# A change to a kernel

A Trainium2 kernel in raw Bass. Each change is traced through the code before it is run; then its result is given, and at the end why.

## The inputs

From the reference program:

~~~python
D_MODEL = 1024
BATCH = 1
SEQ = 512
DEPTH = 1
DEC_BATCH = 8
DEC_SEQ = 8
PAST_LEN = 4096
PAGE_SIZE = 128
HEAD_DIM = 64
N_HEADS_A = 8
WIDTH_A = N_HEADS_A * HEAD_DIM
MOBA_BLOCK = 256
MOBA_TOPK = 3
Q_CHUNK = 128
N_HEADS_B = 8
WIDTH_B = N_HEADS_B * HEAD_DIM
D_DECAY_LORA = 64
D_AAA_LORA = 64
D_GATE_LORA = 128
RWKV_PROJ = 3 * WIDTH_B + D_DECAY_LORA + D_AAA_LORA + D_GATE_LORA
PROJ_W = 3 * WIDTH_A + RWKV_PROJ + 2 * D_MODEL
D_FF = 2816
CONV_W = 3
RMS_EPS = 1e-6
GN_EPS = 64e-5
SPLIT_IN = (WIDTH_A, 2 * WIDTH_A, 3 * WIDTH_A, 3 * WIDTH_A + RWKV_PROJ)
SPLIT_B = (WIDTH_B, 2 * WIDTH_B, 3 * WIDTH_B, 3 * WIDTH_B + D_DECAY_LORA, 3 * WIDTH_B + D_DECAY_LORA + D_AAA_LORA)
kernel_name = 'hybrid_moba_rwkv7_convffn_step'
~~~

The reference program's inputs, by name, type and shape:

~~~text
x_prompt: float32 [1, 512, 1024]
x_sample: float32 [8, 8, 1024]
cache_k: float32 [1, 320, 128, 8, 64]
cache_v: float32 [1, 320, 128, 8, 64]
page_table: int32 [8, 32]
state_wkv: float32 [1, 8, 8, 64, 64]
state_tshift: float32 [1, 8, 1792]
state_conv: float32 [1, 8, 2, 5632]
ln1_g: float32 [1, 1024]
w_in: float32 [1, 1024, 5376]
w_br_a: float32 [1, 512, 1024]
mu: float32 [1, 1792]
w0: float32 [1, 512]
w2: float32 [1, 64, 512]
a0: float32 [1, 512]
a2: float32 [1, 64, 512]
g2: float32 [1, 128, 512]
k_k: float32 [1, 512]
k_a: float32 [1, 512]
r_k: float32 [1, 8, 64]
lnx_g: float32 [1, 512]
lnx_b: float32 [1, 512]
w_br_b: float32 [1, 512, 1024]
w_o: float32 [1, 1024, 1024]
ln2_g: float32 [1, 1024]
w_up: float32 [1, 1024, 5632]
conv_w: float32 [1, 3, 5632]
conv_b: float32 [1, 5632]
w_down: float32 [1, 2816, 1024]
lnf_g: float32 [1024]
~~~

## The kernel

This version passes the check below. Parts that the changes do not touch are left out, as marked.

~~~python
from contextlib import ExitStack
import numpy as np
import concourse.bass as bass
from concourse import mybir
F32 = mybir.dt.float32
F32R = mybir.dt.float32r
I32 = mybir.dt.int32
ALU = mybir.AluOpType
ACT = mybir.ActivationFunctionType
AX = mybir.AxisListType
P = 128
D = 1024
KT = D // P
SEQ = 512
DB, DT = 8, 8
NS = DB * DT
T = SEQ + NS
HALF = T // 2
HD = 64
HP = 4
WA = 512
NPB = 1792 // P
NG = D // P
# ... lines 24 to 30 left out
PAIRS = DB // 2
PER = NBLK + 1
STEPS = PAIRS * PER
# ... lines 34 to 37 left out
SAMPLE_POS = 7
CHUNK_STAGES = 17
# ... lines 40 to 44 left out
C = 64
NCH = SEQ // C
# ... lines 47 to 56 left out
W_GATE = 26
W_OUT = W_GATE + 3 * NG
# ... lines 59 to 68 left out
CV = {}
# ... lines 70 to 120 left out
class Line:
    def __init__(self, eng, sem, base=0):
        self.eng, self.sem, self.base, self.n = eng, sem, base, 0
    def did(self, ins):
        ins.then_inc(self.sem, 1)
        self.n += 1
        return ins
    def settle(self):
        self.eng.wait_ge(self.sem, self.base + self.n)
# ... lines 130 to 160 left out
def layout():
# ... lines 162 to 164 left out
    for i in range(STEPS):
        for part in range(4):
            now += ((5, 2)[i % PER == 0], 0, (12, 4)[i % PER == 0] + (12, 3)[(i + 1) % PER == 0], 0)[part]
            for _ in range(1 + part % 2):
                k = a // 3 % 4 + 1
                if part % 2 and a < 3 * UNITS and (i, part) not in unit_at and unit_free <= now + 5 and 48 * a <= 3 * UNITS * (i + 1):
# ... lines 171 to 175 left out
                    unit_at[i, part] = a
# ... lines 177 to 179 left out
                elif n < STAGES and (i, part) not in chunk_at and chunk_free <= now + (5 if last_unit is None else 8) and now + weight_of(n)[0] / 2 <= 40 + 16.5 * (4 * i + part + 1):
                    if n >= SAMPLE_POS * CHUNK_STAGES + 8 and (last_unit is None or i < last_unit + 4):
# ... lines 182 to 185 left out
                    chunk_at[i, part] = n
                    n += 1
    assert n == STAGES and a == 3 * UNITS, (n, a)
    return chunk_at, unit_at
CHUNK_AT, UNIT_AT = layout()
LAST_UNIT = max(i for i, part in UNIT_AT)
SAMPLE_END = max(i for (i, part), n in CHUNK_AT.items() if n < SAMPLE_POS * CHUNK_STAGES + SAMPLE_STAGES)
# ... lines 193 to 210 stand in the diff
          yT, kT_out, v_out, vs_out, wkvp, tsh_out, conv_out, wkvs):
    ctx = ExitStack()
    with ctx:
        with nc.sbuf_tensor("below_ptab", [P, ARENA], F32), nc.sbuf_tensor("ptab", [1, DB * NPG], I32) as ptab:
            pass
        placed = [0]
        def view(at, *shape, dtype=F32):
            placed[0] += 1
            n = int(np.prod(shape))
            assert at + n <= ARENA and at % ALIGN == 0, (at, n)
            with ExitStack() as scope:
                if at:
                    scope.enter_context(nc.sbuf_tensor(f"before{placed[0]}", [P, at], F32))
                v = scope.enter_context(nc.sbuf_tensor(f"buffer{placed[0]}_at{at}", [P, n], dtype))[:, :]
            if len(shape) == 2:
                return v.rearrange("p (a b) -> p a b", a=shape[0])
            if len(shape) == 3:
                return v.rearrange("p (a b c) -> p a b c", a=shape[0], b=shape[1])
            return v
        def split_view(at, *shape):
            return view(at, *shape, dtype=F32R)
        xh, xl = split_view(37760, KT, T), split_view(4608, KT, T)
        xh1 = split_view(17920, KT, T)
# ... lines 234 to 239 stand in the diff
        wlg = [split_view(27392 + 1024 * i, KT, P) for i in range(4)]
        oah, oal = split_view(4608, HP, T), split_view(13312, HP, T)
        ybh, ybl = split_view(6912, HP, T), split_view(15616, HP, T)
        mh, ml = split_view(22528, KT, T), split_view(17920, KT, T)
        wuh = [split_view(13312 + 1024 * i, KT, P) for i in range(2)]
        hhl = split_view(18176, NF, T)
        WD_AT = (15360, 9216, 10624, 12032)
        wdh = [split_view(a, KH, P) for a in (16768, 37760, 39168, 40576)]
        wdl = [split_view(a, KH, P) for a in WD_AT]
        ps = ctx.enter_context(nc.psum_tensor("ps", [P, 8, 512], F32))
# ... lines 250 to 259 left out
        yb = view(15616, HP, T)
        ub = [view(13312 + 600 * i, 600) for i in range(2)]
        df = view(13312 + 1200, 600)
# ... lines 263 to 269 stand in the diff
        vp = view(2304, 4, WA)
        vsm = view(42368, WA)
        rw = view(25088, 20, T)
        R, K, V, AL, BE = (rw[:, 4 * i:4 * i + 4, :] for i in range(5))
        wad = view(36608, T)
        gd = view(36608 + T, T)
        aa = view(37760, 2, HP, C)
        mm1 = view(38272, 2, HP, C)
        mkv = view(38784, 2, HP, C)
        bk = view(39296, 2, HP, C)
        tt = view(39808, 2, HP, C)
        amt = view(40320, LEVELS - 1, HP, C)
        xx = view(41600, HP, C)
        ww = view(41856, HP, C)
        uu = view(42112, HP, C)
# ... lines 285 to 299 left out
        w2a2, g2 = lo[:, 0:WA], lo[:, WA:2 * WA]
# ... lines 301 to 335 left out
        ident, ones, bones, causal = (cst[:, CV[n]:CV[n] + P] for n in ("ident", "ones", "bones", "causal"))
        geps = cst[:, CV["geps"]:CV["geps"] + 1]
        spread = cst[:, CV["spread"]:CV["spread"] + P]
# ... lines 339 to 356 left out
        def pcol(name, i):
            if isinstance(i, int):
                return pv[:, PV[name] + i:PV[name] + i + 1]
            return pv[:, bass.ds(i + PV[name], 1)]
# ... lines 361 to 366 left out
        def pair(b):
            return ps[:, 2 * b:2 * b + 2, 0:HALF]
        def lin(a):
            return a.rearrange("p (h n) -> p h n", h=2)
        def lin3(a):
            return a.rearrange("p o (h n) -> p (o h) n", h=2)
        def q4(bank, j=0):
            return ps[:, bank, 256 * j:256 * j + 256].rearrange("p (a b) -> p a b", a=HP)
        def q8(bank):
            return ps[:, bank, :].rearrange("p (c a b) -> p c a b", c=2, a=HP)
        def two_banks():
# ... lines 378 to 383 stand in the diff
            for hp in range(HP):
                for half in range(2):
                    yield hp, slice(64 * half, 64 * half + 64)
# ... lines 387 to 389 left out
        w_a, w_g, w_u, w_d = sems("w_in", 4), sems("w_gate", 3), sems("w_up", 4), sems("w_down", 4)
        w_hi, w_lo, xh_ready, xs_even, xs_odd, hh_hi, hh_lo, yb_split, oa_split, st_stored = (sem(n) for n in (
# ... lines 392 to 403 left out
        ch_g, ch_ev, ch_amt, ch_x, ch_xe, ch_d, ch_te, ch_w, ch_we, ch_u, ch_ue, ch_y, ch_ye, ch_s, st_ready = (sem(n) for n in (
            "c_gram", "c_gram_out", "c_levels", "c_x", "c_x_out", "c_d", "c_t", "c_w", "c_w_out", "c_u", "c_u_out",
            "c_y", "c_y_out", "c_s", "state_ready"))
        ss_ex, ss_w, ss_we, ss_u, ss_ue, ss_y, ss_s, ss_st = (sem(n) for n in (
            "ss_exp", "ss_w", "ss_w_out", "ss_u", "ss_u_out", "ss_y", "ss_s", "ss_state"))
        sa_q, sa_lg, sa_lo, sa_gs, sa_ex, sa_tp, sa_tc, sa_pv, sa_oe, sa_m, sa_w, sa_ob, sa_ot, sa_oo = (sem(n) for n in (
            "s_q", "s_logits", "s_lowest", "s_gate_sum", "s_exp", "s_transposed", "s_pt", "s_pv", "s_o_out", "s_least", "s_weights",
            "s_o", "s_ot", "s_oa"))
        gn_mm, gn_dev, gn_sq, gn_rt, gn_nm, gn_aff, gn_out, yb_hi = (sem(n) for n in (
            "gn_mm", "gn_deviation", "gn_sq", "gn_rt", "gn_normed", "gn_affine", "gn_out", "yb_hi"))
        ga_mm, m_done, ga_sig, gn_rc = sem("gate_mm"), sem("m_done"), sem("gate_sigmoid"), sem("gn_inverse")
        ga_free = sems("gate_free", 4)
        o_mm, h_done = sem("o_mm"), sem("h_done")
# ... lines 417 to 424 left out
        def _(e):
            def w_tile(n):
# ... lines 427 to 430 left out
                e.dma_start(wr[n % 4], w_in[IN_ORDER[n]]).then_inc(w_a[n % 4], 16)
# ... lines 432 to 466 left out
            for f in range(FILLS):
# ... lines 468 to 472 left out
                elif f == STATES_OUT:
                    e.wait_ge(ss_st, HP)
# ... lines 475 to 478 left out
                elif f == GATES_IN:
                    e.wait_ge(st_ready, NCH + 1)
                    e.dma_start(wkvp, st[:, :, :].rearrange("p a b -> p (a b)")).then_inc(st_stored, 16)
                    for s in range(2):
                        e.dma_start(wrg[s], w_in[26 + 8 * s]).then_inc(w_g[s], 16)
                    e.dma_start(wrg[2], w_br[0]).then_inc(w_g[2], 16)
                fill(f)
# ... lines 486 to 499 stand in the diff
                elif i >= 4:
                    e.wait_ge(o_mm, i - 3)
                e.dma_start(wrg[(i + 3) % 4], w_o[i]).then_inc(w_a[(i + 3) % 4], 16)
            def up_tiles(it):
                for s in range(4):
                    if it == 0:
                        e.wait_ge(o_mm, (1, 6, 6, 1)[s])
                    else:
                        e.wait_ge(up_mm, it * 4 + (s - 3))
                    e.dma_start(wr[s], tile_of(w_up, it * 2 + (s // 2 + NF * (s % 2)))).then_inc(w_u[s], 16)
            up_tiles(0)
            e.wait_ge(o_mm, KT)
# ... lines 512 to 527 left out
            e.wait_ge(st_stored, 16)
            e.wait_ge(stored, 16 * N_STORES)
        @block.tensor
        def _(e):
# ... lines 532 to 537 left out
            def halves_of(b):
                return [(ps[:, 2 * b + h, 0:HALF], slice(h * HALF, (h + 1) * HALF)) for h in range(2)]
            def padded_of(b):
                return [(ps[:, 2 * b, 0:256], slice(0, 256)), (ps[:, 2 * b + 1, 0:320], slice(256, T))]
            def project(outs, w, act, nk, done, k0=0, start=True, stop=True, a0=0, act_ready=None):
                for k in range(nk):
                    if act_ready is not None:
                        act_ready(a0 + k)
                    i = split_product(outs, (w[0][:, k0 + k, :], w[1][:, k0 + k, :]), (row_of(act[0], a0 + k), row_of(act[1], a0 + k)),
                                      start and k == 0, stop and k == nk - 1)
                i.then_inc(done, 1)
# ... lines 549 to 675 left out
            def gram(n, k):
# ... lines 677 to 680 left out
                if k == 0 and n:
                    e.wait_ge(ch_ye, n - (n > SAMPLE_POS))
                if k == 2:
                    e.wait_ge(st_ready, n + 1 - (n > SAMPLE_POS))
                if k == 0 and n == SAMPLE_POS + 1:
                    e.wait_ge(ss_st, HP)
# ... lines 687 to 711 left out
            def chunk_w(c):
                e.wait_ge(st_ready, c + 1)
                sA = AL[:, :, cols_of(c)]
                for a in range(2):
                    cols = slice(a * C, (a + 1) * C)
# ... lines 717 to 729 left out
            def chunk_y(c):
# ... lines 731 to 739 left out
                for a in range(2):
                    cols = slice(a * C, (a + 1) * C)
# ... lines 742 to 757 left out
            def sample_w(hp):
                if hp == 0:
                    e.wait_ge(s_s0, 16)
                cols = slice(hp * C, (hp + 1) * C)
# ... lines 762 to 774 left out
            def sample_y(hp):
                e.wait_ge(ss_ue, 1)
                cols = slice(hp * C, (hp + 1) * C)
# ... lines 778 to 786 left out
            def sample_s(hp):
                exu, exv = (ex[2], ex[3]) if hp % 2 == 0 else (ex[0], ex[1])
                e.wait_ge(ss_ex, 2 * HP + hp + 1)
                if hp >= 2:
                    e.wait_ge(ss_st, hp - 1)
# ... lines 792 to 859 left out
            def out_turn(p):
                e.wait_ge(sa_ob, p + 1)
                e.wait_ge(sa_oe, min(STEPS, PER * (p + 1) + 12))
                e.transpose(ps[:, 6, 0:P], acc[0], ident).then_inc(sa_ot, 1)
            def chunk_stage(n):
# ... lines 865 to 869 left out
                elif k < 4:
                    gram(number(c), k)
                elif k < 14:
# ... lines 873 to 917 stand in the diff
                if k0 == 0:
                    e.wait_ge(w_lo, W_GATE + gate_tile(c, s) + 1)
# ... lines 920 to 926 stand in the diff
                    i = split_product(halves_of(s), (wh[s][:, k, :], wlg[s][:, k, :]), (xh[:, k, :], xlg[:, k, :]), k == 0, k == KT - 1)
                if k1 == KT:
                    i.then_inc(ga_mm, 1)
            qk_step(0)
            for i in range(STEPS):
                if i:
                    turn_step(i)
                chunk_stage(CHUNK_AT.get((i, 0)))
                end_work(i, 0)
                attention(UNIT_AT.get((i, 1)))
                chunk_stage(CHUNK_AT.get((i, 1)))
# ... lines 938 to 940 left out
                if i + 1 < STEPS:
                    qk_step(i + 1)
                chunk_stage(CHUNK_AT.get((i, 2)))
# ... lines 944 to 947 left out
                chunk_stage(CHUNK_AT.get((i, 3)))
            def branches(c):
                e.wait_ge(w_lo, W_GATE + gate_tile(c, 2) + 1)
                for s, act in ((3, (ybh, ybl)), (2, (oah, oal))):
                    if c:
                        e.wait_ge(ga_free[s], c)
                    else:
# ... lines 955 to 961 stand in the diff
                    if c == 0:
                        out_turn(PAIRS - 1)
                    gate_part(c + 1, 1, 0, KT)
                branches(c)
            for i in range(KT):
                e.wait_ge(w_lo, W_OUT + i + 1)
                if i == 0:
                    e.wait_ge(ga_free[0], NG)
                elif i < 3:
                    e.wait_ge(ga_free[i], NG)
                else:
                    e.wait_ge(h_done, i - 2)
                project(halves_of(i % 3), (wh[i % 3], wlg[(i + 3) % 4]), (mh, ml), KT, o_mm,
                        act_ready=(lambda k: e.wait_ge(m_done, k + 1)) if i == 0 else None)
            for q in range(2 * NF):
                s = q % 4
                e.wait_ge(w_lo, W_UP + q + 1)
                if q < 3:
                    e.wait_ge(h_done, (7, 8, 6)[q])
# ... lines 981 to 984 left out
                project(padded_of(s), (wuh[s % 2], wl[s]), xs, KT, up_mm, act_ready=xn_split(2) if q == 0 else None)
                if q == 0:
                    e.wait_ge(ga_free[3], NG)
                    square_sums(1)
            for i, (c, h) in enumerate(HALVES):
# ... lines 990 to 995 left out
                project(halves_of(c % 3), (wdh[i % 4], wdl[i % 4]), (hhh, hhl), KH, dn_mm, start=(h == 0), stop=(h == 1),
# ... lines 997 to 1000 left out
        def _(e):
            def square_part(n, k):
                if k >= 3:
                    e.wait_ge(sq_sum, 6 * n + k - 2)
                e.activation(sqs[n][k % 2] if k else sqa[n], (x if n else x0)[:, k, :], ACT.Square).then_inc(sq_ready, 1)
            def root(n):
                e.wait_ge(ms_ready, n + 1)
                e.activation(rs, rs, ACT.Sqrt).then_inc(rt_ready, 1)
            def w_split(hi, raw, arrived, n):
                e.wait_ge(arrived, n)
                e.activation(hi[:, :, :], raw, ACT.Copy).then_inc(w_hi, 1)
# ... lines 1012 to 1017 left out
            for k in range(KT):
                e.wait_ge(s_x[k // 2], 16)
                e.activation(xh1[:, k, :], x0[:, k, :], ACT.Copy, scale=pcol("ln1", k)).then_inc(xh_ready, 1)
# ... lines 1021 to 1029 left out
            def lora_out(hp):
                for w, (dst, name) in enumerate(((AL, "w0"), (BE, "a0"))):
                    e.wait_ge(pr_w, 2 * hp + w + 1)
                    e.activation(lin(dst[:, hp, :]), pair(2 + w), ACT.Sigmoid, bias=pcol(name, hp)).then_inc(pr_sig, 1)
            def decays(hp):
# ... lines 1035 to 1038 left out
                e.activation(f, BE[:, hp, :], ACT.Identity, bias=omka[:, hp:hp + 1], scale=pcol("ka", hp)).then_inc(pr_exp, 1)
# ... lines 1040 to 1043 left out
                e.activation(total, total, ACT.Exp, scale=EM05).then_inc(pr_exp, 1)
            for m_ in range(NR + NQ):
# ... lines 1046 to 1051 left out
                elif 2 <= m_ < 6:
                    e.wait_ge(xm_done, m_)
                    e.activation(tmp[m_ - 2], K[:, m_ - 2, :], ACT.Square, scale=pcol("kk", m_ - 2)).then_inc(pr_sq, 1)
# ... lines 1055 to 1058 left out
                elif m_ == 7:
                    e.wait_ge(pr_mx, 1)
                    e.activation(knr, knr, ACT.Sqrt).then_inc(pr_rt, 1)
# ... lines 1062 to 1095 left out
            def weights(p):
                e.wait_ge(sa_m, p + 1)
                e.activation(wt, bm, ACT.Exp, bias=sc[:, 0:1], scale=-1.0).then_inc(sa_w, 1)
            def pt_out(i):
# ... lines 1100 to 1102 left out
                if i % PER == 0:
                    for s in range(2):
                        mine = slice(16 * s, 16 * s + 16)
# ... lines 1106 to 1111 left out
            def chunk_copies(n):
# ... lines 1113 to 1117 left out
                    e.activation(xx[:, :, :], q4(0), ACT.Copy).then_inc(ch_xe, 1)
                elif c is not None and k == 14:
                    e.wait_ge(ch_w, c + 1)
                    e.activation(by_bank(ww), two_banks(), ACT.Copy).then_inc(ch_we, 1)
# ... lines 1122 to 1142 stand in the diff
                    for k in range(2 * (i - LAST_CHUNK) - 2, 2 * (i - LAST_CHUNK)):
                        e.activation(xh[:, k, :], x[:, k, :], ACT.Copy, scale=pcol("ln1", k)).then_inc(xh_ready, 1)
# ... lines 1145 to 1159 stand in the diff
            exp_step(0)
            for i in range(STEPS):
                pt_out(i)
                attention(UNIT_AT.get((i - 1, 3)))
                chunk_copies(CHUNK_AT.get((i, 0)))
                end_work(i, 0)
                chunk_copies(CHUNK_AT.get((i, 1)))
                attention(UNIT_AT.get((i, 1)))
                o_out(i)
                if i + 1 < STEPS:
                    exp_step(i + 1)
                chunk_copies(CHUNK_AT.get((i, 2)))
                end_work(i, 2)
                chunk_copies(CHUNK_AT.get((i, 3)))
                if i > PER and i % PER == 2:
                    weights(i // PER - 1)
            weights(PAIRS - 1)
            def gate_sigmoid(c, s):
                e.wait_ge(ga_free[s], c + 1)
                e.activation(gt[c % 2][s], gt[c % 2][s], ACT.Sigmoid).then_inc(ga_sig, 1)
            for c in range(NG):
                for s in range(2):
# ... lines 1182 to 1189 stand in the diff
                square_part(1, c)
            for i in range(KT):
                if i < 3:
                    e.wait_ge(ga_mm, gate_products(NG - 1, i))
                else:
                    e.wait_ge(o_mm, i - 2)
                w_split(wh[i % 3], wrg[(i + 3) % 4], w_a[(i + 3) % 4], 16 * (i // 4 + 1 + (7, 7, 6, 6)[(i + 3) % 4]))
                if i >= 3:
                    h_out(i - 3)
            w_split(wuh[0], wr[0], w_u[0], 16)
            h_out(KT - 3)
            h_out(KT - 2)
            w_split(wuh[1], wr[1], w_u[1], 16)
# ... lines 1203 to 1207 left out
            for q in range(2 * NF):
# ... lines 1209 to 1214 left out
                e.activation(cc[s], cu[s][:, 2:594], ACT.Identity, bias=pcol("cb", col), scale=pcol("cw2", col)).then_inc(up_c0, 1)
# ... lines 1216 to 1236 left out
        def _(e):
            def w_split(n, lo, raw, hi):
                e.wait_ge(w_hi, n + 1)
                e.tensor_tensor(lo[:, :, :], raw, hi[:, :, :], ALU.subtract).then_inc(w_lo, 1)
# ... lines 1241 to 1245 left out
            def square_sum(n, k):
# ... lines 1247 to 1249 left out
                e.tensor_tensor(sqa[n], sqa[n], sqs[n][k % 2], ALU.add).then_inc(sq_sum, 1)
# ... lines 1251 to 1253 left out
            def decayed(hp):
# ... lines 1255 to 1259 left out
                e.tensor_tensor(R[:, hp, :], R[:, hp, :], up_to, ALU.mult).then_inc(pr_r, 1)
# ... lines 1261 to 1279 left out
                for l in range(LEVELS - 1):
                    i = e.tensor_tensor(amt[:, l, :, :], aa[:, 1, :, :], mone("lvl", 128 + 64 * l), ALU.mult)
                i.then_inc(ch_amt, 1)
# ... lines 1283 to 1290 stand in the diff
                    square_sum(1, i - 3)
            w_split(W_UP, wl[0], wr[0], wuh[0])
            square_sum(1, KT - 3)
            square_sum(1, KT - 2)
            w_split(W_UP + 1, wl[1], wr[1], wuh[1])
            e.wait_ge(o_mm, KT)
# ... lines 1297 to 1321 left out
        def _(e):
# ... lines 1323 to 1350 left out
            for k in range(1, KT - 1):
# ... lines 1352 to 1354 left out
                e.tensor_tensor(sqa[0], sqa[0], sqs[0][k % 2], ALU.add).then_inc(sq_sum, 1)
# ... lines 1356 to 1361 left out
            for j in range(2):
                cols = slice(256 * j, 256 * j + 256)
                for t4 in range(5):
                    bank = ((0, 1, 2, 3, 4), (6, 7, 0, 1, 2))[j][t4]
                    e.wait_ge(v_tile, 5 * j + t4 + 1)
                    if t4 < 4:
                        e.tensor_scalar(vp[:, t4, cols], ps[:, bank, 0:256], rsc[:, t4:t4 + 1], None, ALU.mult).then_inc(v_evac, 1)
                    else:
# ... lines 1370 to 1372 left out
                        e.tensor_copy(vsm[0:NS, cols], d).then_inc(v_evac, 1)
            SH = 2
            e.wait_ge(s_c1, 64)
            def shift(m_, dst):
# ... lines 1377 to 1387 left out
                e.scalar_tensor_tensor(out=dst[:, SEQ:T].rearrange("p (b n) -> p b n", b=DB),
                                       in0=df[:, 513:585].rearrange("p (b n) -> p b n", b=DB)[:, :, 0:8], scalar=mu,
                                       in1=u[:, 514:586].rearrange("p (b n) -> p b n", b=DB)[:, :, 0:8],
                                       op0=ALU.mult, op1=ALU.add).then_inc(xm_done, 1)
# ... lines 1392 to 1435 left out
            for m_ in range(NR + NQ):
# ... lines 1437 to 1440 left out
                else:
# ... lines 1442 to 1448 left out
                    else:
                        e.tensor_tensor(lin(kf[:, c - HP, :]), pair(m_ % 2), lin(rs), ALU.mult).then_inc(qk_out, 1)
                if m_ == 6:
                    e.wait_ge(pr_ss, 1)
                    e.tensor_scalar(lin(knr), pair(2), 1e-24, None, ALU.max).then_inc(pr_mx, 1)
                elif m_ == 8:
                    e.wait_ge(pr_rt, 1)
                    e.reciprocal(knr, knr).then_inc(pr_rc, 1)
# ... lines 1457 to 1480 left out
            e.sem_inc(st_ready, 1)
            e.sem_inc(pr_done, 1)
            def gram_out(n, k):
                masks = ("ms0", "ms1") if n == SAMPLE_POS else ("mp0", "mp1")
                e.wait_ge(ch_g, n * 4 + (k + 1))
                if k == 0:
# ... lines 1487 to 1493 left out
                    e.tensor_tensor(tt[:, :, :, :], tt[:, :, :, :], mpair("eye2"), ALU.add).then_inc(ch_te, 1)
# ... lines 1495 to 1501 left out
            def d_out(c, l):
                e.wait_ge(ch_d, products(c) + (l + 1))
                e.tensor_tensor(tt[:, :, :, :], tt[:, :, :, :], q8(2), ALU.add).then_inc(ch_te, 1)
# ... lines 1505 to 1509 left out
            def new_state(hp):
# ... lines 1511 to 1514 left out
                e.tensor_tensor(s0[:, hp, :, :], s0[:, hp, :, :],
                                lc[:, hp, 8:16].rearrange("p (b o) -> p b o", o=1).to_broadcast([P, DB, C]), ALU.mult).then_inc(ss_st, 1)
# ... lines 1517 to 1563 left out
            def low_step(i):
                p, j = i // PER, i % PER
                e.wait_ge(sa_lg, i + 1)
                if j == 0:
                    d = ps[:, 7, 0:NS]
                    e.tensor_tensor(d, d, cst[:, CV["newm"] + p * NS:CV["newm"] + (p + 1) * NS], ALU.add).then_inc(sa_gs, 1)
# ... lines 1570 to 1573 left out
            def gate_step(i):
                p, j = i // PER, i % PER
                if j:
                    e.wait_ge(sa_ex, i + 1)
                    e.tensor_reduce(gsum[p % 2][:, j - 1:j], ps[:, 7, 0:BLK], AX.X, ALU.add).then_inc(sa_gs, 1)
# ... lines 1579 to 1609 left out
            def combine(p, blocks):
# ... lines 1611 to 1621 left out
                if blocks[-1] == PER - 1:
                    e.wait_ge(own["acc"], (p + 1) * PER)
                    e.tensor_tensor(acc[0], acc[0], acc[1], ALU.add).then_inc(sa_ob, 1)
            def o_rows(p):
                e.wait_ge(sa_ot, p + 1)
# ... lines 1627 to 1633 left out
            def chunk_out(n):
# ... lines 1635 to 1644 left out
                elif k == 16:
                    e.wait_ge(ch_y, c + 1)
                    e.tensor_copy(by_bank(R[:, :, cols_of(c)]), two_banks()).then_inc(ch_ye, 1)
# ... lines 1648 to 1650 left out
                    e.tensor_tensor(st[:, :, :], st[:, :, :], lc[:, :, c:c + 1].to_broadcast([P, HP, C]), ALU.mult).then_inc(st_ready, 1)
# ... lines 1652 to 1659 left out
            def att_norm(u):
# ... lines 1661 to 1663 left out
                la.did(e.reciprocal(rin[:, j:j + 2], rsm[:, j:j + 2]))
                la.settle()
# ... lines 1666 to 1676 left out
                    att_max(a // 3)
                elif a % 3 == 2:
                    att_out(a // 3)
            def att_second(a):
# ... lines 1681 to 1717 stand in the diff
                    e.wait_ge(oa_hi, 1)
                    e.tensor_tensor(oal[:, :, 0:SEQ], oa[:, :, 0:SEQ], oah[:, :, 0:SEQ], ALU.subtract).then_inc(oa_split, 1)
                if (i, part) == (STEPS - 1, 0):
                    for hp in range(HP):
                        e.wait_ge(yb_hi, hp + 1)
                        e.tensor_tensor(ybl[:, hp, :], yb[:, hp, :], ybh[:, hp, :], ALU.subtract).then_inc(yb_split, 1)
                if (i, part) == (STEPS - 1, 2):
                    e.wait_ge(sa_pv, STEPS - 1)
                    gate_out(0, 0)
            def gate_out(c, s):
                e.wait_ge(ga_mm, gate_products(c, s))
                e.tensor_tensor(lin(gt[c % 2][s]), pair(s), lin(rs), ALU.mult).then_inc(ga_free[s], 1)
            low_step(0)
            for i in range(STEPS):
                p, j = i // PER - 1, i % PER
                att_second(UNIT_AT.get((i - 1, 3)))
                chunk_out(CHUNK_AT.get((i, 0)))
# ... lines 1735 to 1764 left out
            e.wait_ge(sa_oo, PAIRS + 1)
# ... lines 1766 to 1768 left out
            for c in range(NG):
# ... lines 1770 to 1773 left out
                for s, g in ((3, g1), (2, g0)):
                    e.wait_ge(ga_sig, 2 * c + s - 1)
                    e.wait_ge(ga_mm, gate_products(c, s))
                    e.tensor_tensor(lin(g), lin(g), pair(s), ALU.mult).then_inc(ga_free[s], 1)
# ... lines 1778 to 1784 left out
                e.tensor_tensor(ml[:, c, :], m[:, c, :], mh[:, c, :], ALU.subtract).then_inc(m_done, 1)
# ... lines 1786 to 1789 left out
            for c in range(KT):
                e.wait_ge(o_mm, c + 1)
                e.tensor_tensor(lin(x[:, c, :]), lin(x[:, c, :]), pair(c % 3), ALU.add).then_inc(h_done, 1)
# ... lines 1793 to 1807 left out
            def taps(q):
# ... lines 1809 to 1815 left out
                e.scalar_tensor_tensor(out=cc[s], in0=cu[s][:, 0:592], scalar=pcol("cw0", col), in1=cc[s],
                                       op0=ALU.mult, op1=ALU.add).then_inc(up_cv, 1)
# ... lines 1818 to 1837 left out
            for c in range(KT):
                e.wait_ge(dn_mm, finished[c])
                e.tensor_tensor(lin(x[:, c, :]), lin(x[:, c, :]), pair(c % 3), ALU.add).then_inc(y_done, 1)
# ... lines 1841 to 1849 left out
    def tiles(w, nk, cols=None):
# ... lines 1851 to 1869 left out
        "w_in": tiles(a["w_in"][0], KT),
        "w_br": np.concatenate([tiles(a["w_br_a"][0], HP), tiles(a["w_br_b"][0], HP)], axis=2),
        "w_o": tiles(a["w_o"][0], KT),
# ... lines 1873 to 1899 left out
~~~

## The check

Each version is built for the chip and then run in the instruction-level simulator with its race detector on. The run must end, and the outputs must be finite and agree with the reference within bounds. A version can fail by a data race, a semaphore race, a deadlock, NaN or inf, wrong values, a read of memory that it has not written, or a refusal by the build. The simulator fills memory that was never written with NaN and refuses most reads of bytes that still belong to an earlier tile.

## Change 1, to the kernel above

~~~diff
--- before.py
+++ after.py
@@ -193,18 +193,19 @@
 LAST_CHUNK = max(i for i, part in CHUNK_AT)
 def fill_behind(i):
     return next(f for f in range(FILLS) if fill_step(f) - RING >= i)
-GN_AT = {(LAST_CHUNK + 1 + k // 2, 2 * (k % 2)): k for k in range(9)}
+EARLY_T = (NCH - 1) * C
+LATE_T = T - EARLY_T
+EARLY_AT = {(max(i for (i, part), n in CHUNK_AT.items() if n < SAMPLE_POS * CHUNK_STAGES) + 1 + k, 2): k for k in range(10)}
+LATE_AT = {(LAST_CHUNK + 1 + k // 2, 2 * (k % 2)): k for k in range(7)}
 STATES_IN, STATES_OUT, X_IN, GATES_IN = (fill_behind(i + 1) for i in (LAST_UNIT, SAMPLE_END, SAMPLE_END + 1, LAST_CHUNK))
-GATE_AT = {(STEPS - 3, 0): (0, 0, 1), (STEPS - 3, 2): (0, 1, 4), (STEPS - 2, 0): (0, 4, 5), (STEPS - 2, 2): (0, 5, 8), (STEPS - 1, 0): (1, 0, 1),
-           (STEPS - 1, 2): (1, 1, 8)}
+GATE_AT = {(STEPS - 4, 2): (0, 0, 3), (STEPS - 3, 0): (0, 3, 4), (STEPS - 3, 2): (0, 4, 7), (STEPS - 2, 0): (0, 7, 8), (STEPS - 2, 2): (1, 0, 3),
+           (STEPS - 1, 0): (1, 3, 4), (STEPS - 1, 2): (1, 4, 8)}
 def gate_products(c, s):
     if s < 2:
         return 4 * c - 1 + s if c else 1 + s
     return 4 * c + (8 - s if c + 1 < NG else 6 - s)
 def gate_tile(c, s):
-    if s < 2:
-        return (s, 3 + s)[c] if c < 2 else 3 * c - 1 + s
-    return min(3 * c + 4, 3 * NG - 1) if c else 2
+    return 3 * c + s
 def unit_of(u):
     return u // 4, u % 4
 def build(nc, xin, kvcache, pages, s0t, sshift, sconv, pvec, consts, lora, w_in, w_br, w_o, w_up, w_down,
@@ -234,6 +235,9 @@
         wh1 = [split_view(22528 + 1024 * i, KT, P) for i in range(2)]
         wl = [split_view(9216 + 1024 * i, KT, P) for i in range(4)]
         wh = [split_view(a, KT, P) for i, a in enumerate((42368, 43392, 10368))]
+        wbh = [wh[2], split_view(36608, KT, P)]
+        wbl = [split_view(a, KT, P) for a in (29440, 30464)]
+        wrb = [view(a, KT, P) for a in (29440, 30464)]
         wvh = [view(25088 + 2048 * i, 2, KT, P, dtype=F32R) for i in range(2)]
         wvl = [view(9216 + 2048 * i, 2, KT, P, dtype=F32R) for i in range(2)]
         xlg = split_view(32000, KT, T)
@@ -263,7 +267,7 @@
         qf, kf = view(13312, HP, T), view(0, HP, T)
         tmp = [view(37760 + T * i, T) for i in range(8)]
         knr = view(43392, T)
-        dsq = [view(34304 + T * i, T) for i in range(4)]
+        dsq = view(34304, HP, T)
         wrg = [view(27392 + 1024 * i, KT, P) for i in range(4)]
         s0 = view(0, HP, DB, 64)
         ex = [view(2048 + 512 * i, DB, 64) for i in range(4)]
@@ -378,6 +382,8 @@
             return ps[:, 0:2, 0:2 * C].rearrange("p b (a n) -> p b a n", a=2)
         def by_bank(a):
             return a.rearrange("p (a b) n -> p b a n", b=2)
+        def late(bank):
+            return ps[:, bank, 0:HP * LATE_T].rearrange("p (a n) -> p a n", a=HP)
         def cols_of(c):
             return slice(SEQ, T) if c is None else slice(c * C, (c + 1) * C)
         def heads():
@@ -486,14 +492,13 @@
                 if f == 2:
                     e.wait_ge(qk_out, 2 * HP)
                     e.dma_start(kT_out, kf[:, :, :]).then_inc(k_stored, 16)
-            for c in range(1, NG + 1):
-                if c < NG:
-                    for s in range(2):
-                        e.wait_ge(ga_mm, gate_products(c - 1, s))
-                        e.dma_start(wrg[s], w_in[c + (26 + 8 * s)]).then_inc(w_g[s], 16)
+            for c in range(1, NG):
+                for s in range(2):
+                    e.wait_ge(ga_mm, gate_products(c - 1, s))
+                    e.dma_start(wrg[s], w_in[c + (26 + 8 * s)]).then_inc(w_g[s], 16)
                 if c > 1:
                     e.wait_ge(ga_mm, gate_products(c - 2, 2))
-                    e.dma_start(wrg[2], w_br[c - 1]).then_inc(w_g[2], 16)
+                e.dma_start(wrb[c % 2], w_br[c]).then_inc(w_g[2], 16)
             for i in range(KT):
                 if i in (1, 2, 3):
                     e.wait_ge(ga_mm, gate_products(NG - 1, i - 1))
@@ -873,45 +878,65 @@
                     (level_x, level_d)[k % 2](c, (k - 4) // 2)
                 else:
                     (chunk_w, chunk_u, chunk_y)[k - 14](c)
-            def head_sums(hp, w, act):
-                for h in range(2):
-                    i = e.matmul(ps[:, 2 * (hp % 2) + h, 0:HALF], w, act[:, h * HALF:(h + 1) * HALF], start=True, stop=True)
-                i.then_inc(gn_mm, 1)
-            def group_norm(k):
+            def early_sums(hp, w, act):
+                e.matmul(ps[:, 3 + hp % 2, 0:EARLY_T], w, act[:, 0:EARLY_T], start=True, stop=True).then_inc(gn_mm, 1)
+            def early_norm(k):
                 pair_ = range(2 * (k % 2), 2 * (k % 2) + 2)
                 if k < 2:
-                    e.wait_ge(ch_ye, NCH)
-                    e.wait_ge(ss_st, HP)
-                    e.wait_ge(st_ready, NCH + 1)
+                    e.wait_ge(ch_ye, NCH - 1)
                     e.wait_ge(at_oe, UNITS)
                     for hp in pair_:
                         if k:
                             e.wait_ge(gn_dev, hp - 1)
-                        head_sums(hp, bones, R[:, hp, :])
-                elif k == 2:
+                        early_sums(hp, bones, R[:, hp, :])
+                elif k == 3:
                     e.wait_ge(gn_sq, HP)
                     for hp in range(HP):
-                        for h in range(2):
-                            i = e.matmul(ps[32 * hp:32 * hp + 32, h, 0:HALF], bones[:, 48:80], dsq[hp][:, h * HALF:(h + 1) * HALF],
-                                         start=True, stop=True)
+                        i = e.matmul(ps[32 * hp:32 * hp + 32, 3, 0:EARLY_T], bones[:, 48:80], dsq[:, hp, 0:EARLY_T], start=True, stop=True)
                     i.then_inc(gn_mm, 1)
-                elif k in (4, 5):
+                elif k in (6, 7):
                     e.wait_ge(gn_rc, 2)
                     for hp in pair_:
-                        if k == 5:
+                        if k == 7:
                             e.wait_ge(gn_nm, hp - 1)
                         r = slice(32 * hp, 32 * hp + 32)
-                        head_sums(hp, spread[r, :], knr[r, :])
-                elif k in (6, 7):
+                        early_sums(hp, spread[r, :], knr[r, :])
+                elif k in (8, 9):
                     for hp in pair_:
-                        if k == 6:
+                        if k == 8:
                             e.wait_ge(gn_nm, hp + 3)
                         else:
                             e.wait_ge(gn_out, hp - 1)
-                        head_sums(hp, g2[:, hp * P:(hp + 1) * P], gd)
+                        early_sums(hp, g2[:, hp * P:(hp + 1) * P], gd)
+            def late_norm(k):
+                if k == 0:
+                    e.wait_ge(ch_ye, NCH)
+                    e.wait_ge(ss_st, HP)
+                    e.wait_ge(st_ready, NCH + 1)
+                    e.wait_ge(gn_out, HP)
+                    for hp in range(HP):
+                        i = e.matmul(late(3)[:, hp, :], bones, R[:, hp, EARLY_T:T], start=True, stop=True)
+                    i.then_inc(gn_mm, 1)
+                elif k == 2:
+                    e.wait_ge(gn_sq, HP + 1)
+                    for hp in range(HP):
+                        i = e.matmul(ps[32 * hp:32 * hp + 32, 4, 0:LATE_T], bones[:, 48:80], dsq[:, hp, EARLY_T:T], start=True, stop=True)
+                    i.then_inc(gn_mm, 1)
+                elif k == 4:
+                    e.wait_ge(gn_rc, 3)
+                    for hp in range(HP):
+                        r = slice(32 * hp, 32 * hp + 32)
+                        i = e.matmul(ps[:, hp, 0:LATE_T], spread[r, :], knr[r, EARLY_T:T], start=True, stop=True)
+                    i.then_inc(gn_mm, 1)
+                elif k == 5:
+                    for hp in range(HP):
+                        i = e.matmul(late(4)[:, hp, :], g2[:, hp * P:(hp + 1) * P], gd[:, EARLY_T:T], start=True, stop=True)
+                    i.then_inc(gn_mm, 1)
             def end_work(i, part):
-                if (i, part) in GN_AT:
-                    group_norm(GN_AT[i, part])
+                if (i, part) in EARLY_AT:
+                    early_norm(EARLY_AT[i, part])
+                if (i, part) in LATE_AT:
+                    late_norm(LATE_AT[i, part])
                 if (i, part) in GATE_AT:
                     gate_part(0, *GATE_AT[i, part])
             def gate_part(c, s, k0, k1):
@@ -920,7 +945,7 @@
                     if c:
                         e.wait_ge(ga_free[s], c)
                     else:
-                        e.wait_ge(gn_out, s + 3)
+                        e.wait_ge(gn_nm, HP + 1)
                 for k in range(k0, k1):
                     if c == 0 and s == 0:
                         xn_split(1)(k)
@@ -955,7 +980,7 @@
                         e.wait_ge((oa_split, yb_split)[s - 2], (2, HP)[s - 2])
                         if s == 3:
                             e.wait_ge(sa_oo, PAIRS + 1)
-                    project(halves_of(s), (wh[2], wlg[2]), act, HP, ga_mm, k0=HP * (s - 2))
+                    project(halves_of(s), (wbh[c % 2], wbl[c % 2]), act, HP, ga_mm, k0=HP * (s - 2))
             for c in range(NG):
                 if c + 1 < NG:
                     gate_part(c + 1, 0, 0, KT)
@@ -1122,21 +1147,36 @@
                 elif c is not None and k == 15:
                     e.wait_ge(ch_u, c + 1)
                     e.activation(uu[:, :, :], q4(2), ACT.Copy).then_inc(ch_ue, 1)
-            def group_norm(k):
+            def early_norm(k):
                 if k == 2:
                     for hp in range(HP):
                         e.wait_ge(gn_dev, hp + 1)
-                        e.activation(dsq[hp], R[:, hp, :], ACT.Square).then_inc(gn_sq, 1)
+                        e.activation(dsq[:, hp, 0:EARLY_T], R[:, hp, 0:EARLY_T], ACT.Square).then_inc(gn_sq, 1)
                 elif k == 3:
                     e.wait_ge(gn_mm, HP + 1)
-                    e.activation(lin(knr), pair(0), ACT.Sqrt, bias=geps, scale=1.0 / HD).then_inc(gn_rt, 1)
-                elif k in (6, 7):
-                    for hp in range(2 * (k % 2), 2 * (k % 2) + 2):
+                    e.activation(knr[:, 0:EARLY_T], ps[:, 3, 0:EARLY_T], ACT.Sqrt, bias=geps, scale=1.0 / HD).then_inc(gn_rt, 1)
+                elif k in (7, 8):
+                    for hp in range(2 * (k - 7), 2 * (k - 7) + 2):
                         e.wait_ge(gn_nm, hp + 1)
-                        e.activation(R[:, hp, :], R[:, hp, :], ACT.Identity, bias=pcol("lb", hp), scale=pcol("lg", hp)).then_inc(gn_aff, 1)
+                        e.activation(R[:, hp, 0:EARLY_T], R[:, hp, 0:EARLY_T], ACT.Identity, bias=pcol("lb", hp),
+                                     scale=pcol("lg", hp)).then_inc(gn_aff, 1)
+            def late_norm(k):
+                if k == 1:
+                    e.wait_ge(gn_dev, HP + 1)
+                    e.activation(dsq[:, :, EARLY_T:T], R[:, :, EARLY_T:T], ACT.Square).then_inc(gn_sq, 1)
+                elif k == 2:
+                    e.wait_ge(gn_mm, 3 * HP + 3)
+                    e.activation(knr[:, EARLY_T:T], ps[:, 4, 0:LATE_T], ACT.Sqrt, bias=geps, scale=1.0 / HD).then_inc(gn_rt, 1)
+                elif k == 5:
+                    e.wait_ge(gn_nm, HP + 1)
+                    for hp in range(HP):
+                        e.activation(R[:, hp, EARLY_T:T], R[:, hp, EARLY_T:T], ACT.Identity, bias=pcol("lb", hp),
+                                     scale=pcol("lg", hp)).then_inc(gn_aff, 1)
             def end_work(i, part):
-                if (i, part) in GN_AT:
-                    group_norm(GN_AT[i, part])
+                if (i, part) in EARLY_AT:
+                    early_norm(EARLY_AT[i, part])
+                if (i, part) in LATE_AT:
+                    late_norm(LATE_AT[i, part])
                 if part == 2 and LAST_CHUNK < i <= LAST_CHUNK + KT // 2:
                     e.wait_ge(s_x[0], 32)
                     e.wait_ge(st_ready, NCH + 1)
@@ -1145,15 +1185,15 @@
                 if part == 2 and i in (STEPS - 5, STEPS - 4):
                     s = i - STEPS + 5
                     if s:
-                        e.wait_ge(gn_mm, 2 * HP + 1)
+                        e.wait_ge(gn_mm, 3 * HP + 4)
                     w_split(wh[s], wrg[s], w_g[s], 16)
                 if (i, part) == (STEPS - 3, 2):
                     e.wait_ge(sa_pv, STEPS - 2)
                     e.activation(oah[:, :, 0:SEQ], oa[:, :, 0:SEQ], ACT.Copy).then_inc(oa_hi, 1)
                 if (i, part) == (STEPS - 2, 2):
                     e.wait_ge(sa_pv, STEPS - 1)
+                    e.wait_ge(gn_out, HP + 1)
                     for hp in range(HP):
-                        e.wait_ge(gn_out, hp + 1)
                         e.activation(ybh[:, hp, :], yb[:, hp, :], ACT.Copy).then_inc(yb_hi, 1)
                 if (i, part) == (STEPS - 1, 0):
                     w_split(wh[2], wrg[2], w_g[2], 16)
@@ -1182,8 +1222,11 @@
                     gate_sigmoid(c, s)
                     if c + 1 < NG:
                         w_split(wh[s], wrg[s], w_g[s], 16 * (c + 2))
-                if c:
-                    w_split(wh[2], wrg[2], w_g[2], 16 * (c + 1))
+                if c == 0:
+                    e.wait_ge(sa_ot, PAIRS)
+                    e.wait_ge(st_stored, 16)
+                if c + 1 < NG:
+                    w_split(wbh[(c + 1) % 2], wrb[(c + 1) % 2], w_g[2], 16 * (c + 2))
             def h_out(c):
                 e.wait_ge(h_done, c + 1)
                 e.activation(xh[:, c, :], x[:, c, :], ACT.Copy, scale=pcol("ln2", c)).then_inc(xh_ready, 1)
@@ -1283,8 +1326,11 @@
             for n in range(NCH + 1):
                 stage(n)
             for n in range(3 * NG):
-                s = next(s for s in range(3) if n in [gate_tile(c, s) for c in range(NG)])
-                w_split(W_GATE + n, wlg[s], wrg[s], wh[s])
+                c, s = n // 3, n % 3
+                if s < 2:
+                    w_split(W_GATE + n, wlg[s], wrg[s], wh[s])
+                else:
+                    w_split(W_GATE + n, wbl[c % 2], wrb[c % 2], wbh[c % 2])
             for i in range(KT):
                 w_split(W_OUT + i, wlg[(i + 3) % 4], wrg[(i + 3) % 4], wh[i % 3])
                 if i >= 4:
@@ -1681,37 +1727,55 @@
                 if a is not None and a % 3 == 0:
                     att_norm(a // 3)
             gl = Line(e, own["gn"])
-            def group_norm(k):
+            def early_norm(k):
                 pair_ = range(2 * (k % 2), 2 * (k % 2) + 2)
                 if k < 2:
                     for hp in pair_:
                         e.wait_ge(gn_mm, hp + 1)
-                        e.scalar_tensor_tensor(out=lin(R[:, hp, :]), in0=pair(hp % 2), scalar=-1.0 / HD, in1=lin(R[:, hp, :]),
-                                               op0=ALU.mult, op1=ALU.add).then_inc(gn_dev, 1)
-                elif k == 3:
+                        e.scalar_tensor_tensor(out=R[:, hp, 0:EARLY_T], in0=ps[:, 3 + hp % 2, 0:EARLY_T], scalar=-1.0 / HD,
+                                               in1=R[:, hp, 0:EARLY_T], op0=ALU.mult, op1=ALU.add).then_inc(gn_dev, 1)
+                elif k in (4, 5):
                     e.wait_ge(gn_rt, 1)
-                    for h in range(2):
-                        cols = slice(h * HALF, (h + 1) * HALF)
-                        e.reciprocal(knr[:, cols], knr[:, cols]).then_inc(gn_rc, 1)
-                elif k in (5, 6):
-                    for hp in range(2 * (k - 5), 2 * (k - 5) + 2):
+                    cols = slice((k - 4) * (EARLY_T // 2), (k - 3) * (EARLY_T // 2))
+                    e.reciprocal(knr[:, cols], knr[:, cols]).then_inc(gn_rc, 1)
+                elif k in (6, 7):
+                    for hp in pair_:
                         e.wait_ge(gn_mm, HP + 2 + hp)
-                        e.tensor_tensor(lin(R[:, hp, :]), lin(R[:, hp, :]), pair(hp % 2), ALU.mult).then_inc(gn_nm, 1)
-                elif k in (7, 8):
-                    for hp in range(2 * (k - 7), 2 * (k - 7) + 2):
+                        e.tensor_tensor(R[:, hp, 0:EARLY_T], R[:, hp, 0:EARLY_T], ps[:, 3 + hp % 2, 0:EARLY_T], ALU.mult).then_inc(gn_nm, 1)
+                elif k in (8, 9):
+                    for hp in pair_:
                         e.wait_ge(gn_aff, hp + 1)
-                        gl.did(e.tensor_tensor(R[:, hp, :], R[:, hp, :], yb[:, hp, :], ALU.add))
+                        gl.did(e.tensor_tensor(R[:, hp, 0:EARLY_T], R[:, hp, 0:EARLY_T], yb[:, hp, 0:EARLY_T], ALU.add))
                         gl.settle()
                         e.wait_ge(gn_mm, 2 * HP + 2 + hp)
-                        e.tensor_tensor(lin(yb[:, hp, :]), lin(R[:, hp, :]), pair(hp % 2), ALU.mult).then_inc(gn_out, 1)
+                        e.tensor_tensor(yb[:, hp, 0:EARLY_T], R[:, hp, 0:EARLY_T], ps[:, 3 + hp % 2, 0:EARLY_T], ALU.mult).then_inc(gn_out, 1)
+            def late_norm(k):
+                if k == 0:
+                    e.wait_ge(gn_mm, 3 * HP + 2)
+                    e.scalar_tensor_tensor(out=R[:, :, EARLY_T:T], in0=late(3), scalar=-1.0 / HD, in1=R[:, :, EARLY_T:T],
+                                           op0=ALU.mult, op1=ALU.add).then_inc(gn_dev, 1)
+                elif k == 3:
+                    e.wait_ge(gn_rt, 2)
+                    e.reciprocal(knr[:, EARLY_T:T], knr[:, EARLY_T:T]).then_inc(gn_rc, 1)
+                elif k == 4:
+                    e.wait_ge(gn_mm, 3 * HP + 4)
+                    e.tensor_tensor(R[:, :, EARLY_T:T], R[:, :, EARLY_T:T], ps[:, 0:4, 0:LATE_T], ALU.mult).then_inc(gn_nm, 1)
+                elif k == 6:
+                    e.wait_ge(gn_aff, 2 * HP)
+                    gl.did(e.tensor_tensor(R[:, :, EARLY_T:T], R[:, :, EARLY_T:T], yb[:, :, EARLY_T:T], ALU.add))
+                    gl.settle()
+                    e.wait_ge(gn_mm, 3 * HP + 5)
+                    e.tensor_tensor(yb[:, :, EARLY_T:T], R[:, :, EARLY_T:T], late(4), ALU.mult).then_inc(gn_out, 1)
             def end_work(i, part):
-                if (i, part) in GN_AT:
-                    group_norm(GN_AT[i, part])
+                if (i, part) in EARLY_AT:
+                    early_norm(EARLY_AT[i, part])
+                if (i, part) in LATE_AT:
+                    late_norm(LATE_AT[i, part])
                 if part == 2 and LAST_CHUNK < i <= LAST_CHUNK + KT // 2:
                     for k in range(2 * (i - LAST_CHUNK) - 2, 2 * (i - LAST_CHUNK)):
                         e.wait_ge(xh_ready, KT + k + 1)
                         if k == 4:
-                            e.wait_ge(gn_mm, HP + 1)
+                            e.wait_ge(gn_mm, 3 * HP + 3)
                         e.scalar_tensor_tensor(out=xlg[:, k, :], in0=x[:, k, :], scalar=pcol("ln1", k), in1=xh[:, k, :],
                                                op0=ALU.mult, op1=ALU.subtract).then_inc((xs_even, xs_odd)[k % 2], 1)
                 if (i, part) == (STEPS - 2, 0):
~~~

### Trace

1. The diff, hunk by hunk.
   - Constants: `EARLY_T`=7*64=448, `LATE_T`=576-448=128. `EARLY_AT` has ten slots and `LATE_AT` seven. `GATE_AT` starts at STEPS-4. `gate_tile` becomes 3c+s.
   - Views: `wbh` = 10368 and 36608; `wbl` and `wrb` = 29440 and 30464. `dsq` becomes one [HP,T] view at 34304. New helper `late(bank)`.
   - Sync queue: `w_br[c]` goes to `wrb[c % 2]` on `w_g[2]`, c=1..7, guarded only for c>1.
   - TensorE: early/late norm in banks 3, 4 and 0..3; the gate waits on `gn_nm`; branches use `wbh`/`wbl`.
   - ScalarE: early/late norm, changed `gn_mm` and `gn_out` waits, branch splits one chunk ahead.
   - Split loop: tiles in order n=3c+s. VectorE: early/late norm, `xlg` wait 3*HP+3.

2. `gn_mm` values. Early k0,1 give 1..4, k3 gives 5, k6,7 give 6..9, k8,9 give 10..13. Late k0 gives 14, k2 15, k4 16, k5 17. VectorE waits HP+2+hp=6..9 and 2*HP+2+hp=10..13, then 14, 16 and 17. ScalarE waits 5 and 15. All match.

3. Other norm counts. `gn_dev` reaches 4, then 5; `gn_sq` 4, then 5; `gn_rc` 2, then 3; `gn_nm` 4, then 5; `gn_aff` 4, then 8, met by `wait_ge(gn_aff, 2 * HP)`; `gn_out` 4, then 5. Each wait has a producer.

4. Does reuse of banks 3 and 4 collide? Early hp=2 waits `gn_dev`>=1 and hp=3 waits 2. k3 rewrites bank 3 after `gn_sq`>=4, which follows `gn_dev` 4. k6 follows `gn_rc` 2, which follows the square root's read of bank 3. k7 waits `gn_nm` 1 and 2, k8 waits 3 and 4, k9 waits `gn_out` 1 and 2. Late k0 waits `gn_out`>=4. Closed among the norm's own accesses; other users of bank 3 during the sample stages are in lines left out.

5. Row tiles: late k4 reads `spread[r, :]` with r in four row groups. The Trainium skill's PSUM page says TensorE writes from different row tiles into one bank collide. Here the outputs are `ps[:, hp, 0:LATE_T]`, banks 0, 1, 2, 3, one per row tile. In early k6,7 hp=2 shares bank 3 with hp=0 but waits for `gn_nm`>=1.

6. Does early `dsq` overwrite BE, still used by chunk 7 and the sample? BE is 25088+16*576=34304, same layout. Early writes columns 0:448; the chunk reads 448:512 and the sample 512:576. Disjoint. `xlg` k=4 starts at 32000+4*576=34304 and waits `gn_mm`>=15, after late k2, the last read of `dsq`.

7. Program slots: early k0 waits `at_oe`>=`UNITS` at the first step after chunk 6. Whether the last unit precedes that slot, and whether early k9 precedes late k0, depends on left-out parts of `layout()`. Neither is decided here.

8. Tile order: ScalarE splits 0, 1, 2 in the steps, then for c=0 tiles 3, 4 and 5 (`wbh[1]`), for c=1 tiles 6, 7 and 8. The split loop takes n=3c+s and `W_GATE + gate_tile(c, s) + 1` agrees. `wbh[1]`, 36608..37632, overlaps columns 0:448 of `gd`; the last read of any part of `gd` is late k5, behind `gn_out`>=5 on ScalarE.

9. Branch raws and `ga_mm`: gate(0,0)=1, gate(0,1)=2, gate(1,0)=3, gate(1,1)=4, branches(0)=5 and 6. c=1: `w_br[1]` goes to 30464 after `ga_mm`>=2. c=2: `w_br[2]` goes to 29440 after `gate_products(0, 2)`=6, when branches(0) has finished with `wbl[0]`. c=7: `w_br[7]` goes to `wrb[1]`=30464 after `gate_products(5, 2)`=26, so branches(5) is done. Reuse inside the loop closes.

10. Two transfers on `w_g[2]`: does ScalarE's wait for 32 precede `w_br[2]`? `w_br[2]` follows `ga_mm` 6, which needs only tiles up to 4. ScalarE's wait for `w_br[1]` belongs to tile 5, and no printed line makes `ga_mm` 6 depend on it. The skill's DMA page says two transfers in flight on one semaphore can meet a wait before the first has landed. At c=1 too, `w_br[1]` is not tied to the wait for 16. This is a possible semaphore race, dependent on how late `w_br[1]` lands.

11. What follows `w_br[7]` on the queue? The `w_o` loop: `if i in (1, 2, 3)` waits on `ga_mm`, `elif i >= 4` waits on `o_mm`, and i=0 has no wait. Its target is `wrg[(0 + 3) % 4]` = `wrg[3]` = 27392+3*1024 = 30464..31488. That is exactly `wrb[1]` and `wbl[1]`. Before the change the gate tiles used only `wrg[0..2]`, so slot 3 was idle.

12. Does anything else order that write? `w_br[7]` is issued and `e.dma_start(wrg[3], w_o[0])` comes immediately after. `w_br[7]` is still to be written, read by ScalarE in `w_split(wbh[1], wrb[1], w_g[2], 128)`, subtracted in place into `wbl[1]`, and read by branches(7), giving `ga_mm` 31 and 32. The last queue wait is 26. The skill's DMA page states that two DMAs through the same engine are not ordered in their writes, so the queue does not separate even the two writes; the engine reads have no edge at all.

13. The other first `w_o` tiles: i=1 to `wrg[0]` waits `gate_products(7, 0)`=27; i=2 to `wrg[1]` waits 28; i=3 to `wrg[2]`, which holds `wbl[0]`, waits 32. Branches(6), the last user of `wbl[0]`, ends at 30. These close; only i=0 is open.

14. Weighing. The unguarded `w_o[0]` transfer into 30464..31488 conflicts with `w_br[7]`'s write, its split and its matmul reads on every schedule. The shared `w_g[2]` is earlier in the run but rests on timing and on how increments are judged. The slot questions of step 7 remain unseen. The forecast is a data race on that SBUF buffer, with the semaphore race as the second candidate.

Verdict before the run: it fails with a data race (chance of passing: 4 in 100).

### Result

The version read memory that it had not written, or went out of bounds.

~~~text
RuntimeError: Attempt to read data for sbuf tensor buffer16_at29440 (id: 39) accessed memory that's potentially conflicting with
  - buffer73_at29440 (line 225, 
~~~

## Trying a fix

Counting `view` calls from `xh`, buffer16_at29440 is `wrb[0]`. The cut message gives line 225, the `v =` line of `view`, to buffer73_at29440; 27392+2*1024=29440 makes that likely `wrg[2]`. `w_br[0]` is loaded into `wrg[2]` and ScalarE splits it from there, but the changed loop at n=2 subtracts from `wrb[0]`: a second tensor over the same bytes, whose owner is still `wrg[2]`. A repair must give the raw tile one tensor; making `wrb` the slice `wrg[2:4]` covers load, splits and later `w_o` tiles at once. Two more faults of this buffer sharing are mended: step 12's unguarded `w_o[0]` needs `ga_mm` 32, and step 10's `w_br[2]` follows neither the wait for 32 nor its counted increments.

~~~diff
--- before.py
+++ after.py
@@ -238,5 +238,4 @@
         wbh = [wh[2], split_view(36608, KT, P)]
         wbl = [split_view(a, KT, P) for a in (29440, 30464)]
-        wrb = [view(a, KT, P) for a in (29440, 30464)]
         wvh = [view(25088 + 2048 * i, 2, KT, P, dtype=F32R) for i in range(2)]
         wvl = [view(9216 + 2048 * i, 2, KT, P, dtype=F32R) for i in range(2)]
@@ -270,4 +269,5 @@
         dsq = view(34304, HP, T)
         wrg = [view(27392 + 1024 * i, KT, P) for i in range(4)]
+        wrb = wrg[2:4]
         s0 = view(0, HP, DB, 64)
         ex = [view(2048 + 512 * i, DB, 64) for i in range(4)]
@@ -499,8 +499,9 @@
                 if c > 1:
                     e.wait_ge(ga_mm, gate_products(c - 2, 2))
+                e.wait_ge(w_g[2], 16 * c)
                 e.dma_start(wrb[c % 2], w_br[c]).then_inc(w_g[2], 16)
             for i in range(KT):
-                if i in (1, 2, 3):
-                    e.wait_ge(ga_mm, gate_products(NG - 1, i - 1))
+                if i < 4:
+                    e.wait_ge(ga_mm, gate_products(NG - 1, (2, 0, 1, 2)[i]))
                 elif i >= 4:
                     e.wait_ge(o_mm, i - 3)
~~~

Every raw branch tile is now read through the tensor that was written. The queue waits 16*c before `w_br[c]`, so its increments follow those that each earlier wait counts, and `w_o[0]` follows the last product, 32. Neither wait can close a cycle: the earlier transfers are already issued, and product 32 needs no `w_o` tile. The remaining risk is `wbh[1]` at 36608 and other users of these bytes in left-out lines, which the stopped run never reached. Chance of passing: 77 in 100.

The patched version passed the check.

The run confirms the four edits together, not each alone, and not on a chip. Sharing one tensor cures the refused read without changing its bytes or order. The waits add real order, and more than needed: `w_o[1]` and `w_o[2]` could follow `ga_mm` 27 and 28 but now queue behind 32. That step 10's `w_br[2]` "follows neither" rests partly on left-out lines; no run tested it.

## Why change 1 failed

The deciding rule is the check's own: bytes belong to the tensor that last wrote them, and most reads through another tensor, this subtract's among them, are refused even where address, size and type agree. Before the change, load, split and subtract of each branch tile all used `wrg[2]`. A chip would read the right bytes here, provided that the 16 counts ScalarE waits for are all from `w_br[0]`: the subtract waits for `w_hi`, which then follows the load.

The two hazards mended beside it have rules of their own. A write needs an edge from the last reader, which `w_o[0]` lacked once slot 3 was in use. An increment that a wait does not count must follow that wait or the increments that it counts; the patched queue's own wait supplies the second.

The trace in hindsight. Step 8 stopped short. It matched tile numbers ("The split loop takes n=3c+s") and never asked under which name tile 2 was loaded, though that load, its split and the new read are all printed. Step 14's forecast of a data race was therefore wrong: the hazard that it ranked first is met only after the refused read.

The fault of steps 11 and 12 stands in the code, but the failing run stopped before reaching it. In the patched version i=0 waits for 32.

Step 10's doubt about `w_g[2]` was not run either. Timing is the wrong test for it; what counts is whether the later transfer is ordered after the wait or after the increments counted. The patched queue waits for 16*c before each `w_br[c]`. The counts of steps 9 and 13 (26, 27, 28, 30, 32) are right when recounted.

To carry over. When a change adds a second view over bytes that an existing view already covers, check for every read, on the first trip too, that its bytes were last written through the same view, because this checker tracks which tensor owns the bytes and the address alone does not settle it.
